# Finish of the last output tile in the final down projection: the closing contraction step moved to separate PSUM tiles, with half-width adds and stores

A Trainium2 kernel in Tile, reviewed for correctness before it was run.

## The reference

~~~python
import jax, jax.numpy as jnp
from jax import lax
import numpy as np
D_MODEL = 2048
BATCH = 1
SEQ = 256
DEPTH = 2
N_MIXERS = 2
N_ATTN_LAYERS = (DEPTH + N_MIXERS - 1) // N_MIXERS
N_RNN_LAYERS = DEPTH // N_MIXERS
GRID_W = 64
ROPE_THETA = 10000.0
HEAD_DIM = 128
N_Q_HEADS = D_MODEL // HEAD_DIM
N_KV_HEADS = 4
GQA_GROUP = N_Q_HEADS // N_KV_HEADS
Q_BLOCK = 128
ROPE_AXIS_DIM = HEAD_DIM // 2
ROPE_FREQS = ROPE_AXIS_DIM // 2
QKV_DIM = (N_Q_HEADS + 2 * N_KV_HEADS) * HEAD_DIM
D_RNN = D_MODEL
RNN_BLOCK_W = 256
RNN_BLOCKS = D_RNN // RNN_BLOCK_W
CONV_W = 4
CONV_LEFT = 2
CONV_RIGHT = CONV_W - 1 - CONV_LEFT
LRU_C = 8.0
D_FF = -(-8 * D_MODEL // (3 * 256)) * 256
EPS = 1e-6
kernel_name = "hybrid_axial_gqa_rglru_encoder"
def rms_norm(x, g):
    xf = x.astype(jnp.float32)
    y = xf * lax.rsqrt(jnp.mean(xf * xf, axis=-1, keepdims=True) + EPS)
    return (y * g.astype(jnp.float32)).astype(x.dtype)
def axial_rope_tables(seq_len):
    rows_n = seq_len // GRID_W
    freqs = ROPE_THETA ** (-jnp.arange(ROPE_FREQS, dtype=jnp.float32) / ROPE_FREQS)
    row_ang = jnp.arange(rows_n, dtype=jnp.float32)[:, None, None] * freqs
    col_ang = jnp.arange(GRID_W, dtype=jnp.float32)[None, :, None] * freqs
    shape = (rows_n, GRID_W, ROPE_FREQS)
    ang = jnp.stack([jnp.broadcast_to(row_ang, shape), jnp.broadcast_to(col_ang, shape)], axis=-2)
    ang = ang.reshape(seq_len, 2, ROPE_FREQS)
    return jnp.cos(ang), jnp.sin(ang)
def apply_axial_rope(x, cos, sin):
    xr = x.astype(jnp.float32).reshape(*x.shape[:-1], 2, 2, ROPE_FREQS)
    x1, x2 = xr[..., 0, :], xr[..., 1, :]
    c = cos[None, :, None]
    s = sin[None, :, None]
    out = jnp.stack([x1 * c - x2 * s, x2 * c + x1 * s], axis=-2)
    return out.reshape(x.shape).astype(x.dtype)
def attention_mixer(h, w_qkv, q_gain, k_gain, w_o, cos, sin):
    b, s, _ = h.shape
    qkv = h @ w_qkv
    q, k, v = jnp.split(qkv, [N_Q_HEADS * HEAD_DIM, (N_Q_HEADS + N_KV_HEADS) * HEAD_DIM], axis=-1)
    q = q.reshape(b, s, N_Q_HEADS, HEAD_DIM)
    k = k.reshape(b, s, N_KV_HEADS, HEAD_DIM)
    v = v.reshape(b, s, N_KV_HEADS, HEAD_DIM)
    q = apply_axial_rope(rms_norm(q, q_gain), cos, sin) * (HEAD_DIM ** -0.5)
    k = apply_axial_rope(rms_norm(k, k_gain), cos, sin)
    n_blocks = s // Q_BLOCK
    qb = q.reshape(b, n_blocks, Q_BLOCK, N_KV_HEADS, GQA_GROUP, HEAD_DIM).transpose(1, 0, 2, 3, 4, 5)
    def one_block(q_blk):
        sc = jnp.einsum('bqkgd,bskd->bkgqs', q_blk, k).astype(jnp.float32)
        p = jax.nn.softmax(sc, axis=-1).astype(v.dtype)
        return jnp.einsum('bkgqs,bskd->bqkgd', p, v)
    o = lax.map(one_block, qb)
    o = o.transpose(1, 0, 2, 3, 4, 5).reshape(b, s, N_Q_HEADS * HEAD_DIM)
    return o @ w_o
def depthwise_conv_centred(x, w, bias):
    y = lax.conv_general_dilated(
        x, w[:, None, :], window_strides=(1,), padding=[(CONV_LEFT, CONV_RIGHT)],
        dimension_numbers=('NWC', 'WIO', 'NWC'), feature_group_count=x.shape[-1])
    return y + bias
def block_diag_linear(x, w, bias):
    b, s, _ = x.shape
    xb = x.reshape(b, s, RNN_BLOCKS, RNN_BLOCK_W)
    return jnp.einsum('bsni,nij->bsnj', xb, w).reshape(b, s, D_RNN) + bias
def rg_lru(x, w_a, b_a, w_i, b_i, lam, reverse):
    xf = x.astype(jnp.float32)
    r = jax.nn.sigmoid(block_diag_linear(xf, w_a, b_a).astype(jnp.float32))
    i = jax.nn.sigmoid(block_diag_linear(xf, w_i, b_i).astype(jnp.float32))
    log_a = -LRU_C * r * jax.nn.softplus(-lam.astype(jnp.float32))
    a = jnp.exp(log_a)
    u = jnp.sqrt(-jnp.expm1(2.0 * log_a)) * (i * xf)
    def combine(e1, e2):
        a1, b1 = e1
        a2, b2 = e2
        return a1 * a2, a2 * b1 + b2
    _, hs = lax.associative_scan(combine, (a, u), axis=1, reverse=reverse)
    return hs
def recurrent_mixer(h, w_in, conv_w, conv_b, w_a, b_a, w_i, b_i, lam, w_out):
    xy = h @ w_in
    xb, yb = jnp.split(xy, 2, axis=-1)
    yb = jax.nn.gelu(yb, approximate=True)
    xb = depthwise_conv_centred(xb, conv_w, conv_b)
    h_fwd = rg_lru(xb, w_a[0], b_a[0], w_i[0], b_i[0], lam[0], reverse=False)
    h_bwd = rg_lru(xb, w_a[1], b_a[1], w_i[1], b_i[1], lam[1], reverse=True)
    out = (h_fwd + h_bwd).astype(h.dtype) * yb
    return out @ w_out
def swiglu(h, w_gate, w_up, w_down):
    return (jax.nn.silu(h @ w_gate) * (h @ w_up)) @ w_down
def setup_inputs(seed: int = 0) -> dict:
    key = jax.random.key(seed)
    ks = jax.random.split(key, 24)
    f32 = jnp.float32
    def nrm(k, shape, fan_in):
        return jax.random.normal(k, shape, f32) * (fan_in ** -0.5)
    def small(k, shape, scale=0.01):
        return jax.random.normal(k, shape, f32) * scale
    u = jax.random.uniform(ks[15], (N_RNN_LAYERS, 2, D_RNN), f32, minval=0.9, maxval=0.999)
    s_lam = u ** (1.0 / LRU_C)
    rnn_lambda = jnp.log(s_lam) - jnp.log1p(-s_lam)
    return {
        "x": jax.random.normal(ks[0], (BATCH, SEQ, D_MODEL), f32),
        "norm_mix": 1.0 + small(ks[1], (DEPTH, D_MODEL), 0.02),
        "norm_ffn": 1.0 + small(ks[2], (DEPTH, D_MODEL), 0.02),
        "attn_w_qkv": nrm(ks[3], (N_ATTN_LAYERS, D_MODEL, QKV_DIM), D_MODEL),
        "attn_q_gain": 1.0 + small(ks[4], (N_ATTN_LAYERS, HEAD_DIM), 0.02),
        "attn_k_gain": 1.0 + small(ks[5], (N_ATTN_LAYERS, HEAD_DIM), 0.02),
        "attn_w_o": nrm(ks[6], (N_ATTN_LAYERS, N_Q_HEADS * HEAD_DIM, D_MODEL), N_Q_HEADS * HEAD_DIM),
        "rnn_w_in": nrm(ks[7], (N_RNN_LAYERS, D_MODEL, 2 * D_RNN), D_MODEL),
        "rnn_conv_w": nrm(ks[8], (N_RNN_LAYERS, CONV_W, D_RNN), CONV_W),
        "rnn_conv_b": small(ks[9], (N_RNN_LAYERS, D_RNN)),
        "rnn_w_a": nrm(ks[10], (N_RNN_LAYERS, 2, RNN_BLOCKS, RNN_BLOCK_W, RNN_BLOCK_W), RNN_BLOCK_W),
        "rnn_b_a": small(ks[11], (N_RNN_LAYERS, 2, D_RNN)),
        "rnn_w_i": nrm(ks[12], (N_RNN_LAYERS, 2, RNN_BLOCKS, RNN_BLOCK_W, RNN_BLOCK_W), RNN_BLOCK_W),
        "rnn_b_i": small(ks[13], (N_RNN_LAYERS, 2, D_RNN)),
        "rnn_lambda": rnn_lambda,
        "rnn_w_out": nrm(ks[14], (N_RNN_LAYERS, D_RNN, D_MODEL), D_RNN),
        "ffn_w_gate": nrm(ks[16], (DEPTH, D_MODEL, D_FF), D_MODEL),
        "ffn_w_up": nrm(ks[17], (DEPTH, D_MODEL, D_FF), D_MODEL),
        "ffn_w_down": nrm(ks[18], (DEPTH, D_FF, D_MODEL), D_FF),
    }
def reference(x, norm_mix, norm_ffn, attn_w_qkv, attn_q_gain, attn_k_gain, attn_w_o,
              rnn_w_in, rnn_conv_w, rnn_conv_b, rnn_w_a, rnn_b_a, rnn_w_i, rnn_b_i,
              rnn_lambda, rnn_w_out, ffn_w_gate, ffn_w_up, ffn_w_down):
    seq_len = x.shape[1]
    cos, sin = axial_rope_tables(seq_len)
    for i in range(DEPTH):
        j = i // N_MIXERS
        h = rms_norm(x, norm_mix[i])
        if i % N_MIXERS == 0:
            mix = attention_mixer(h, attn_w_qkv[j], attn_q_gain[j], attn_k_gain[j], attn_w_o[j], cos, sin)
        else:
            mix = recurrent_mixer(h, rnn_w_in[j], rnn_conv_w[j], rnn_conv_b[j], rnn_w_a[j], rnn_b_a[j],
                                  rnn_w_i[j], rnn_b_i[j], rnn_lambda[j], rnn_w_out[j])
        x = x + mix
        x = x + swiglu(rms_norm(x, norm_ffn[i]), ffn_w_gate[i], ffn_w_up[i], ffn_w_down[i])
    return x
_drawn_inputs = setup_inputs
def setup_inputs(seed=0):
    import zlib
    import numpy as np
    out = dict(_drawn_inputs(seed))
    spreads = {}
    factors = {'norm_mix': 3.765,
     'norm_ffn': 2.669,
     'attn_q_gain': 8.0,
     'attn_k_gain': 8.0,
     'rnn_b_a': 44.938,
     'rnn_b_i': 32.626,
     'rnn_conv_b': 3.228}
    for name, (base, spread) in spreads.items():
        noise = np.random.default_rng([zlib.crc32(name.encode()), seed]).standard_normal(out[name].shape)
        drawn = base * np.exp(spread * noise) if base else spread * noise
        out[name] = __import__('jax').numpy.asarray(drawn.astype(out[name].dtype))
    for name, factor in factors.items():
        out[name] = (out[name] * factor).astype(out[name].dtype)
    return out
~~~

## The kernel before

This version passed the check below.

Parts that the change does not touch are left out, as marked.

~~~python
from contextlib import ExitStack
from functools import partial
import numpy as np
import concourse.bacc as bacc
import concourse.bass as bass
import concourse.tile as tile
from concourse import mybir
from concourse._compat import with_exitstack
from concourse.bass_utils import run_bass_kernel_spmd
F32 = mybir.dt.float32
F32R = mybir.dt.float32r
AF = mybir.ActivationFunctionType
ALU = mybir.AluOpType
AX = mybir.AxisListType
P = 128
S = 256
D = 2048
KT = D // P
NQ = 16
NKV = 4
GROUP = NQ // NKV
NBLK = 8
DFF = 5632
PARTS = [12, 16, 16]
THREE, TWO, SHORT = (1, 3, 5), (2, 5), 6
READY = 6
FOURTH, FOUR_STEPS, MORE = (3, 7), (1, 0, 3, 2, 5, 4, 7, 6), 7
FIRST_STEPS = (0, 1, 2, 4, 3, 6, 5, 7)
HALF = 8
WIDE = 512
NCOL = D // WIDE
FOUR = WIDE // P
COMMON = {"nsq", "nr", "nrt", "rsq_s", "nj", "ndg", "nrb"}
LOW = {"cb", "xc", "gl"}
EPS = 1e-6
LRU_C = 8.0
GRID_W = 64
WARM = 10
NORM = 31
FIRST = 6
KEY_SCALE = 20
KEY_TURN = (62, 68)
TURN_Q = (20, 40)
SCORES = (30, 38, 62, 70)
TURN_P = (16, 16, 20, 20)
VALUES = (62, 98)
GATE_BUFS = 4
WHEN = (18, 25, 32, 39, 42, 46, 50, 54, 58, 60, 62, 64, 66, 70, 74)
WHEN_FIRST = (28, 34, 38, 42) + WHEN[4:]
WHEN_LAST = (5, 9, 13, 17, 19, 20, 21, 24, 33, 34, 35, 36, 37, 38, 39, 40, 41, 42, 43)
PK = {}
# ... lines 52 to 58 left out
PKW = _o
PK0 = 32
AXES = [64 * a + 32 * h + f for h in range(2) for a in range(2) for f in range(32)]
@with_exitstack
def trunk(ctx, tc, w, out):
    nc = tc.nc
    act, dve, pool, pe, sync = nc.scalar, nc.vector, nc.gpsimd, nc.tensor, nc.sync
    cst = ctx.enter_context(tc.tile_pool(name="cst", bufs=1))
    wp = ctx.enter_context(tc.tile_pool(name="wp", bufs=3))
    xp = ctx.enter_context(tc.tile_pool(name="xp", bufs=16))
    tp = ctx.enter_context(tc.tile_pool(name="tp", bufs=2))
    scope = [tp]
    ps_a = ctx.enter_context(tc.tile_pool(name="ps_a", bufs=4, space=bass.MemoryType.PSUM))
    ps_m = ctx.enter_context(tc.tile_pool(name="ps_m", bufs=4, space=bass.MemoryType.PSUM))
    ffn_scope = ctx.enter_context(ExitStack())
    uid = [0]
    def nm(s):
        uid[0] += 1
        return f"{s}_{uid[0]}"
    def tmp(tag, shape=(P, S), dt=F32, bufs=2):
        pl = tp if tag in COMMON else scope[-2] if tag in LOW else scope[-1]
        return pl.tile(list(shape), dt, tag=tag, name=nm(tag), bufs=bufs)
    newest = {}
    def follow(i, j):
        tc.add_manual_dep(
# ... lines 84 to 88 left out
    line = {}
    def in_line(eng, i):
        if eng in line:
            if line[eng] is not None:
                follow(i, line[eng])
            line[eng] = i
        return i
    due = {}
    def not_after(i, ahead=3, eng="dve"):
        due.setdefault((taken[0] + ahead, eng), []).append(i)
    def settled(i, n, eng="dve"):
        for k in [k for k in due if k[0] <= n and k[1] == eng]:
            for j in due.pop(k):
                follow(i, j)
    def load_half(src, n, pieces=1, then=None, before=None):
        raw = wp.tile([P, HALF, P], F32, tag="raw", name=nm("raw"), bufs=6)
        hi = wp.tile([P, HALF, P], F32R, tag="hi", name=nm("hi"), bufs=5)
        lo = wp.tile([P, HALF, P], F32R, tag="lo", name=nm("lo"), bufs=5)
        for i in range(pieces):
            sl = slice(i * n // pieces, (i + 1) * n // pieces)
            newest["load"] = sync.dma_start(out=raw[:, sl, :], in_=src[:, sl, :])
        newest["raw"] = raw
        if then:
# ... lines 112 to 114 left out
        for i in range(pieces):
            sl = slice(i * n // pieces, (i + 1) * n // pieces)
            newest["tiles"] = hi, lo
            newest["cast"] = in_line("act", act.copy(hi[:, sl, :], raw[:, sl, :]))
            settled(newest["cast"], taken[0] - 1, "act")
            rest = in_line("dve", dve.tensor_tensor(lo[:, sl, :], raw[:, sl, :], hi[:, sl, :].bitcast(F32), ALU.subtract))
            settled(rest, taken[0] - 1)
        return [(hi[:, i, :], lo[:, i, :]) for i in range(n)]
# ... lines 123 to 129 left out
    def unit_seven(i):
        return THREE + (MORE,) if i in FOURTH else THREE
    def unit_plan(i):
        steps = FOUR_STEPS if i in FOURTH else range(KT // 2) if i else FIRST_STEPS
        return pair_plan(steps, 1 + max(steps.index(n) for n in unit_seven(i)))
    def down_plan(n, alone):
        if alone:
            return pair_plan(range(n), 0)
        return pair_plan(range(n), SHORT - 2 if n == SHORT else 1 + TWO[-1])
    seven_at, ffn_ends = [], []
    def down_seven(n, alone):
        return () if alone else THREE[:2] if n == SHORT else THREE
    def ffn_order(l, base):
        units = [wide(f"w_gate{l}"), wide(f"w_up{l}")]
        seq, i = [], 0
        def add(k, cols, forms):
            if k in forms:
                seven_at.append(base + len(seq))
            seq.extend(src[j + k] for src, j in cols)
        for p, n in enumerate(PARTS):
            for _ in range(n // FOUR):
                unit = i // (KT // 2)
# ... lines 152 to 154 left out
            down = wide(f"w_down{l}_{p}")
            for c in range(0, len(down), n):
                alone = l == 0 and p == len(PARTS) - 1 and c > 0
                for k, cols in down_plan(n // 2, alone):
                    add(k, [(down, c + n // 2 * j) for j in cols], down_seven(n // 2, alone))
        ffn_ends.append(base + len(seq))
        return seq
    def groups(name, *cols):
# ... lines 163 to 168 left out
    order += groups("w_o", *((i, c) for c in (2, 3) for i in steps))
    order += ffn_order(0, len(order))
    for b in range(-1, NBLK):
        xin = range(2 * b + 2, 2 * b + 4) if b + 1 < NBLK else []
        yin = range(KT + 2 * b, KT + 2 * b + 2) if b >= 0 else []
        both = [halves(w["w_in"][c], KT) for c in (*xin, *yin)]
        order += [t[i] for i in range(2) for t in both] if b < 0 else sum(both, [])
    order += groups("w_out", *((i, c) for i, cols in pair_plan(steps, READY) for c in cols))
    order += groups("w_out", *((i, c) for c in (2, 3) for i in steps))
    order += ffn_order(1, len(order))
    taken = [0]
    def half():
# ... lines 181 to 189 left out
        if n < KT:
            if v == 1 and i % 2 and i + 1 < KT // 2:
                load_x(2 * i + 2, 4)
            if v == 0:
# ... lines 194 to 208 left out
    def step():
        clock[0] += 1
        due = [i for i, (t, _) in enumerate(waiting) if t <= clock[0]]
        if due:
            waiting.pop(due[0])[1]()
# ... lines 214 to 216 left out
    def new_acc():
        return ps_a.tile([P, 2 * S], F32, tag="acc", name=nm("acc"))
    def token_half(accs, xs, k0):
        half()
        settle(2)
        hi, lo = (flat(t) for t in newest["tiles"])
        end = k0 + 2 == KT
        for k, a in ((0, 0), (1, 0), (0, 1), (1, 1)) if end else ((0, 0), (0, 1), (1, 0), (1, 1)):
            xh, xl = (xs[k0 + k][:, o + a * P : o + (a + 1) * P] for o in (0, S))
            for n, (x, wt) in enumerate(((xh, hi), (xh, lo), (xl, hi))):
                pe.matmul(
                    accs[a], x, wt[:, k, :], start=(k0 + k == 0 and n == 0), stop=(end and k == 1 and n == 2)
                )
            step()
            step()
    def project_tokens(xs):
        accs = [new_acc() for _ in range(2)]
        for k0 in range(0, len(xs), 2):
            token_half(accs, xs, k0)
        return accs
# ... lines 237 to 241 left out
    def settle(n=1):
        while owed and n:
            owed.pop(0)()
            n -= 1
    coming, ahead = [], []
    def fetch_next():
        if not coming:
            return
        src = order[coming.pop(0) + 1][0]
        t = fp[1].tile([P, HALF, P], F32, tag="sr", name=nm("sr"), bufs=2)
# ... lines 252 to 254 left out
    def seven_forms():
# ... lines 256 to 259 left out
        r1, w1 = flat(newest["raw"]), [flat(t) for t in newest["tiles"]]
        x = fp[1].tile([P, WIDE], F32, tag="wx", name=nm("wx"), bufs=1)
        xh, xl = (fp[1].tile([P, 3, WIDE], F32R, tag=n, name=nm(n), bufs=1) for n in ("wxh", "wxl"))
        sync.dma_start(out=x, in_=square(order[i + 1][0][:, :FOUR, :]))
        raw = ahead.pop(0)
        r2 = flat(raw)
        in_line("dve", dve.tensor_tensor(x, x, r1[:, 0, :], ALU.add))
        hi, lo = (wp.tile([P, HALF, P], F32R, tag=n, name=nm(n), bufs=5) for n in ("hi", "lo"))
        in_line("act", act.copy(hi, raw))
        in_line("act", act.copy(xh[:, 0, :], x))
        in_line("dve", dve.tensor_tensor(r1[:, 0, :], r2[:, 0, :], r1[:, 0, :], ALU.add))
        in_line("dve", dve.tensor_tensor(r1[:, 1, :], r1[:, 0, :], r1[:, 1, :], ALU.add))
        settled(in_line("dve", dve.tensor_tensor(lo, raw, hi[:].bitcast(F32), ALU.subtract)), taken[0] - 1)
        in_line("act", act.copy(xh[:, 1:, :], r1))
        in_line("dve", dve.tensor_tensor(xl[:, 0, :], x, xh[:, 0, :].bitcast(F32), ALU.subtract))
        in_line("dve", dve.tensor_tensor(xl[:, 1:, :], r1, xh[:, 1:, :].bitcast(F32), ALU.subtract))
        w2 = [flat(hi), flat(lo)]
        fetch_next()
        return [[t[:, k, :] for t in w] for w, k in ((w1, 0), (w1, 1), (w2, 0), (w2, 1), ((xh, xl), 0), ((xh, xl), 1), ((xh, xl), 2))]
    def x_forms(h0, h1, tag, behind=None):
        y = fp[0].tile([P, 8, P], F32, tag="tb", name=nm("tb"))
        for i, h in enumerate((h0, h1)):
            o, hi, lo = y[:, 2 * i : 2 * i + 2, :].rearrange("p a t -> p (a t)"), h[:, :S].bitcast(F32), h[:, S:].bitcast(F32)
            made = dve.tensor_tensor(o, hi, lo, ALU.add)
            if behind is not None:
                follow(made, behind)
        y4 = y[:].rearrange("p i (q t) -> p i q t", t=32)
        return rounded(y4, y4[:, :2], y4[:, 1:4:2], y4[:, 0], y4[:, 2], tag)
    def plain_forms(f, k, tag):
        y = fp[0].tile([P, 8, P], F32, tag="tb", name=nm("tb"))
        f = f[:].rearrange("p (h q) (k t) -> p k h q t", h=2, k=FOUR)
        y4 = y[:].rearrange("p i (q t) -> p i q t", t=32)
        return rounded(y4, f[:, k], f[:, k : k + 2, 1], f[:, k, 0], f[:, k + 1, 0], tag)
    def rounded(y, pair, other, first, second, tag):
        dve.tensor_tensor(y[:, 4:6], pair, other, ALU.subtract)
        dve.tensor_tensor(y[:, 6], first, y[:, 5], ALU.subtract)
        dve.tensor_tensor(y[:, 7], second, y[:, 6], ALU.subtract)
        y = y[:, 4:].rearrange("p i q t -> p i (q t)")
        t = fp[1].tile([P, 2, 4, P], F32R, tag=tag, name=nm(tag), bufs=1)
        act.copy(t[:, 0], y)
        dve.tensor_tensor(t[:, 1], y, t[:, 0].bitcast(F32), ALU.subtract)
        return [(t[:, 0, i, :], t[:, 1, i, :]) for i in (1, 2, 0, 3)]
    def project_pair(xs, forms, plan, middle, done, ready=None):
        banks = [[], []]
        begun = set()
        def bank(j, a):
            while len(banks[j]) <= a:
                banks[j].append(new_acc())
            return banks[j][a]
        def product(acc, x, wt, last=False):
            for i, (a, b) in enumerate(((x[0], wt[0]), (x[0], wt[1]), (x[1], wt[0]))):
                pe.matmul(acc, a, b, start=id(acc) not in begun, stop=last and i == 2)
                begun.add(id(acc))
            step()
            step()
        def tokens(k, a):
            return [xs[k][:, o + a * P : o + (a + 1) * P] for o in (0, S)]
        seven = [n for n, cols in plan if n in forms]
        for i, (n, cols) in enumerate(plan):
            if n in forms:
                s1, s2, s3, s4 = forms[n]
                b11, b21, t3, b22, t1, t2, t4 = seven_forms()
                settle(3)
                if n == seven[0]:
                    p1, q6, q5, q7 = (ps_m.tile([P, WIDE], F32, tag="pm", name=nm("pm")) for _ in range(4))
                last = n == seven[-1]
                product(p1, tokens(2 * n, 0), b11, last)
                product(bank(0, 0), tokens(2 * n + 1, 0), b21)
                product(bank(1, 0), s4, b22)
                product(q7, s3, t3, last)
                product(q5, s1, t1, last)
                product(q6, s2, t2, last)
                product(bank(0, 1), tokens(2 * n + 1, 1), t4)
                if last:
                    middle(p1, q5, q6, q7)
                continue
            if len(cols) == 1 and i and len(plan[i - 1][1]) == 2:
                settle(-1)
                if ready:
                    ready()
            end = n == plan[-1][0]
            for j in cols:
                half()
                if i:
                    settle(2 if len(owed) > 6 else 1)
                hi, lo = (flat(t) for t in newest["tiles"])
                for a in range(2):
                    for k in range(2):
                        product(bank(j, a), tokens(2 * n + k, a), (hi[:, k, :], lo[:, k, :]), end and k == 1)
                if end:
                    done(j, banks[j])
    def merge(p1, q5, q6, q7):
        g, u = (fp[1].tile([P, 2, WIDE], F32, tag=t, name=nm(t), bufs=1) for t in ("fg", "fu"))
        act.copy(g[:, 0, :], p1)
        dve.tensor_tensor(g[:, 1, :], q6, g[:, 0, :], ALU.subtract)
        dve.tensor_tensor(u[:, 0, :], q5, g[:, 1, :], ALU.add)
        dve.tensor_tensor(g[:, 1, :], q7, g[:, 1, :], ALU.subtract)
        dve.tensor_tensor(u[:, 1, :], u[:, 0, :], q7, ALU.subtract)
        return g, u
    def three(o, hi, lo, x, start, stop):
        pe.matmul(o, hi, x[:, :S], start=start, stop=False)
        pe.matmul(o, hi, x[:, S:], start=False, stop=False)
        pe.matmul(o, lo, x[:, :S], start=False, stop=stop)
    def sums(acc, wt, xs, k0):
        for k, (hi, lo) in enumerate(wt, k0):
            three(acc, hi, lo, xs[k], k == 0, k == len(xs) - 1)
            step()
    def project_sum(xs):
        bank = new_acc()
        for k0 in range(0, len(xs), HALF):
            sums(bank[:, :S], half(), xs, k0)
        return bank[:, :S], bank[:, S:]
    def project_two(xs, late):
        banks = [new_acc() for _ in range(2)]
        for t in banks:
            sums(t[:, :S], half(), xs, 0)
        rest = [half() for _ in range(2)]
        n = len(xs) - HALF - late
        for t, wt in zip(banks, rest):
            sums(t[:, :S], wt[:n], xs, HALF)
        for t, wt in zip(banks, rest):
            sums(t[:, :S], wt[n:], xs, HALF + n)
            yield t[:, :S], t[:, S:]
    def split(dst, src):
        i = dve.tensor_copy(dst[:, :S], src)
        newest["split"] = dve.tensor_tensor(dst[:, S:], src, dst[:, :S].bitcast(F32), ALU.subtract)
        return i
    x_tok = cst.tile([P, 2, NCOL, WIDE], F32, tag="x", name="x_tok")
    ident = cst.tile([P, P], F32, tag="ident", name="ident")
    pk = cst.tile([P, PKW], F32, tag="pk", name="pk")
    at = ctx.enter_context(ExitStack())
    ap = at.enter_context(tc.tile_pool(name="ap", bufs=2))
    scope.append(ap)
    xq = [ap.tile([P, 4, S], F32, tag=f"kv{k}", name=f"x{k}", bufs=1) for k in range(KT // 4)]
    x_sb = [xq[k // 4][:, k % 4, :] for k in range(KT)]
    cn = ap.tile([P, 2 * S], F32, tag="cn", name="cn", bufs=1)
    ones = cst.tile([P, P], F32, tag="ones", name="ones")
    gn = ap.tile([P, 2, P], F32, tag="gn", name="gn", bufs=1)
    act.dma_start(out=pk[:, :PK0], in_=w["pk"][:, :PK0])
    pool.memset(ones, 1.0)
    idle = ps_m.tile([P, P], F32, tag="pm", name=nm("pm"))
    for i in range(WARM):
        pe.matmul(idle, ones, ones, start=True, stop=True)
    def col(name, i):
        o = PK[name] + i
        return pk[:, o : o + 1]
    class Norm:
        def __init__(self, gname, gofs, seven=False):
            self.g = (gname, gofs)
            self.seven, self.forms = seven, {}
            self.xs = []
            self.sums = tmp("nsq", (P, 2, NCOL))
        def operand(self, x, wide=False):
            g = col(self.g[0], self.g[1] + len(self.xs))
            t = xp.tile([P, 2 * S], F32R, tag="xg", name=nm("xg"), bufs=16)
            hi, lo = (t[:, o : o + S] for o in (0, S))
# ... lines 416 to 421 left out
        def add(self, c):
            last = c == NCOL - 1
            parts = []
            fields = {}
            def first():
                for a in range(2):
                    act.activation(tmp("nj", (P, WIDE), mybir.dt.bfloat16, 1), x_tok[:, a, c, :], AF.Square, accum_out=self.sums[:, a, c : c + 1])
                if last and self.seven:
                    self.finish()
                fields["b"] = fp[0].tile([P, 2, FOUR, P], F32, tag="tb", name=nm("tb"))
                fields["f"] = fp[0].tile([P, 8, FOUR, 32], F32, tag="tf", name=nm("tf"))
                for a in range(2):
                    dve.transpose(fields["b"][:, a, :, :], x_tok[:, a, c, :])
            def copies(q):
                b, f = fields["b"], fields["f"]
                behind = None if last else [line.get(e) for e in ("act", "dve")]
                for i in range(4):
                    o, y = f[32 * i : 32 * i + 32, q::4, :, :], b[32 * q : 32 * q + 32, :, i, :]
                    n = (dve.tensor_copy if i % 2 else act.copy)(o, y.rearrange("p a (k t) -> p a k t", k=FOUR))
                    if behind and behind[i % 2] is not None:
                        follow(n, behind[i % 2])
            def operands():
                for k in range(FOUR):
                    self.operand(fields["f"][:, :, k, :], True)
                if last and not self.seven:
                    for e, i in zip(("act", "dve"), newest["operand"]):
                        not_after(i, 4, e)
                    self.finish()
                for n in THREE if self.seven else ():
                    if FOUR * c <= 2 * n < FOUR * c + FOUR:
                        self.forms[n] = x_forms(self.xs[2 * n], self.xs[2 * n + 1], f"nf{n}")
            owed.extend([first, *(partial(copies, q) for q in range(4)), operands])
            if last:
                settle(-1)
        def finish(self):
# ... lines 457 to 459 left out
            self.rt = rsqrt(ms, "nr")
            if not self.seven:
                self.spread()
        def spread(self):
            dg = tmp("ndg", bufs=1)
            for a in range(2):
                dve.tensor_scalar(dg[:, a * P : (a + 1) * P], ident, self.rt[:, a : a + 1], None, ALU.mult)
            def stage():
                pst = ps_m.tile([P, 2 * S], F32, tag="pm", name=nm("pm"))
                for a in range(2):
                    sl = slice(a * P, a * P + P)
                    pe.matmul(pst[:, sl], ones, dg[:, sl], start=True, stop=True)
                self.r = tmp("nrb", bufs=1)
                act.copy(self.r, pst[:, :S])
            later(NORM, stage)
    fp = []
    def open_ffn():
        fp[:] = [ffn_scope.enter_context(tc.tile_pool(name=nm(s), bufs=1)) for s in ("fq", "fp")]
    def rsqrt(v, tag):
        shape = v.shape
        r = tmp(tag, shape)
        t = tmp("rsq_t" if shape[1] == S else "rsq_s", shape)
        table_act(t, v, AF.Ln)
        table_act(r, t, AF.Exp, scale=-0.5)
        dve.tensor_tensor(t, v, r, ALU.mult)
        dve.scalar_tensor_tensor(t, t, -0.5, r, ALU.mult, ALU.mult)
        dve.scalar_tensor_tensor(r, t, 1.5, r, ALU.add, ALU.mult)
        return r
    def output(xs, norm, ready):
        def done(c, accs):
            for a, acc in enumerate(accs):
                y = x_tok[:, a, c, :]
                not_after(dve.tensor_tensor(y, y, acc, ALU.add))
            norm.add(c)
        project_pair(xs, {}, pair_plan(range(KT // 2), READY), None, done, ready)
        for c in (2, 3):
            done(c, project_tokens(xs))
    def down(n, xs, forms, norm=None, end=False):
        for c in (0, 2):
            def middle(*banks):
                g, u = merge(*banks)
                for j, t in enumerate((g, u)):
                    for a in range(2):
                        y = x_tok[:, a, c + j, :]
                        dve.tensor_tensor(y, y, t[:, a, :], ALU.add)
            def done(j, accs):
                for a in range(2):
                    m = 2 if end and c + j == NCOL - 1 else 1
                    for i in range(m):
                        sl = slice(i * WIDE // m, (i + 1) * WIDE // m)
                        y = x_tok[:, a, c + j, sl]
                        not_after(dve.tensor_tensor(y, y, accs[a][:, sl], ALU.add))
                        if end:
                            sync.dma_start(out=out[:, a, c + j, sl], in_=y)
                if norm is not None:
                    norm.add(c + j)
            alone = norm is not None and c > 0
            project_pair(xs, {} if alone else forms, down_plan(n // 2, alone), middle, done)
    prev = [None]
    def table_op(i):
        if prev[0] is not None:
            follow(i, prev[0])
        prev[0] = i
    def table_act(*a, **k):
        table_op(act.activation(*a, **k))
    def ln_exp_tables():
        table_op(act.preload_act_table_set("natural_log_exp_and_others"))
    ln_exp_tables()
    n0 = Norm("norm_mix", 0)
    def load_x(k0, n):
        a = k0 % 4
        sync.dma_start(out=xq[k0 // 4][:, a : a + n, :], in_=w["x"][:, k0 : k0 + n, :])
    def scale_x(i):
        for k in range(2 * i, 2 * i + 2):
            j = n0.operand(x_sb[k])
            if i:
                follow(j, newest["cast"])
    ebt = ap.tile([P, 2], F32, tag="ebt", name="ebt", bufs=1)
    msq = ap.tile([P, 2, 2], F32, tag="msq", name="msq", bufs=1)
    tabs = [ap.tile([P, 2, 2, P], F32, tag=f"rope{k}", name=f"rope{k}", bufs=1) for k in range(2)]
    r_t = []
    def load_tokens(a):
        follow(sync.dma_start(out=x_tok[:, a], in_=w["xt"][:, a]), newest["load"])
    def token_squares(a):
        for i in range(2):
            t, o = (v.rearrange("p c f -> p (c f)") for v in (x_tok[:, a, 2 * i : 2 * i + 2, :], xq[2 * a + i]))
            newest["cast"] = follow(act.activation(o, t, AF.Square, accum_out=msq[:, a, i : i + 1]), newest["cast"])
    def load_tables():
        sync.dma_start(out=cn, in_=w["cn"][:, : 2 * S])
        sync.dma_start(out=ident, in_=w["cn"][:, 2 * S :])
        sync.dma_start(out=gn, in_=w["gn"])
        act.mul(gn[:, 0, :], gn[:, 0, :], float(P) ** -0.5)
        for i, t in enumerate(tabs):
            g = gn[:, i : i + 1, :].broadcast_to([P, 4, P])
            dve.tensor_tensor(t[:].rearrange("p s a f -> p (s a) f"), cn[:].rearrange("p (s f) -> p s f", s=4), g, ALU.mult)
    def first_rms():
        ms = tmp("ms0", (P, 2), bufs=1)
        dve.tensor_tensor(ms, msq[:, :, 0], msq[:, :, 1], ALU.add)
        dve.tensor_scalar(ebt, ms, EPS / D, EPS * EPS, ALU.mult, ALU.add)
        dve.tensor_scalar(ms, ms, 1.0 / D, EPS, ALU.mult, ALU.add)
# ... lines 560 to 562 left out
    def squares(accs):
        ms = tmp("hms", (P, 2, FOUR))
        for a, acc in enumerate(accs):
            for h in range(FOUR):
                act.activation(tmp("hj", (P, P), mybir.dt.bfloat16, 1), heads(acc)[:, h, :], AF.Square, accum_out=ms[:, a, h : h + 1])
        return ms
    def rope(accs, tab):
        q = tmp("hq", (P, 2, WIDE))
        for a, acc in enumerate(accs):
            t = tmp("hb", (P, FOUR, 2, P // 2))
            c = tab[:, 0, a : a + 1, :].broadcast_to([P, FOUR, P])
            s = tab[:, 1, a : a + 1, :].broadcast_to([P, FOUR, P]).rearrange("p h (i f) -> p h i f", i=2)
            dve.tensor_tensor(heads(q[:, a, :]), heads(acc), c, ALU.mult)
            dve.tensor_tensor(t[:, :, ::-1, :], acc.rearrange("p (h i f) -> p h i f", h=FOUR, i=2), s, ALU.mult)
            dve.tensor_tensor(q[:, a, :], q[:, a, :], t[:].rearrange("p h i f -> p (h i f)"), ALU.add)
        return q
# ... lines 579 to 583 left out
    def turn_heads(src, i, dst):
        pst = ps_m.tile([P, 2, S], F32, tag="pm", name=nm("pm"))
        for h in range(2):
            for a in range(2):
                o = (2 * i + h) * P
                pe.transpose(pst[:, h, a * P : (a + 1) * P], src[:, a, o : o + P], ident)
        act.copy(dst[:, 0], pst)
        dve.tensor_tensor(dst[:, 1], pst, dst[:, 0].bitcast(F32), ALU.subtract)
    kT, vt = [], []
    def keys(accs):
# ... lines 594 to 601 left out
        for i in range(2):
            t = ap.tile([P, 2, 2, S], F32R, tag=f"kv{i}", name=f"kv{i}", bufs=1)
            kT.extend((t[:, 0, h, :], t[:, 1, h, :]) for h in range(2))
            later(KEY_TURN[i], partial(turn_heads, k, i, t))
    def values(accs):
        vt.extend(ap.tile([P, 2, WIDE], F32R, tag=f"kv{i}", name=f"kv{i}", bufs=1) for i in (2, 3))
        for a, acc in enumerate(accs):
            r = r_t[0][:, a : a + 1]
            act.activation(vt[0][:, a, :], acc, AF.Copy, scale=r)
            dve.scalar_tensor_tensor(vt[1][:, a, :], acc, r, vt[0][:, a, :].bitcast(F32), ALU.mult, ALU.subtract)
    kv = [[new_acc() for _ in range(2)], [ps_m.tile([P, WIDE], F32, tag="pm", name=nm("pm")) for _ in range(2)]]
    for k0 in range(0, KT, 2):
        for accs in kv:
            token_half(accs, n0.xs, k0)
            if k0 == KT - 2 and accs is kv[0]:
                keys(accs)
    later(FIRST, first_rms)
    later(FIRST + 1, partial(values, kv[1]))
    def attend(g, accs):
# ... lines 621 to 629 left out
        def scores(h):
            sc = ps_m.tile([P, 2, S], F32, tag="pm", name=nm("pm"))
            qt, kt = qs[h // 2], kT[g]
            for a in range(2):
                hi, lo = (qt[:, i, h % 2, a * P : (a + 1) * P] for i in range(2))
                for n, (x, y) in enumerate(((hi, kt[0]), (hi, kt[1]), (lo, kt[0]))):
                    pe.matmul(sc[:, a, :], x, y, start=n == 0, stop=n == 2)
            mx = tmp("mx", (P, 2))
            dve.tensor_reduce(mx, sc, AX.X, ALU.max, negate=True)
# ... lines 639 to 641 left out
            for a in range(2):
                o = slice(a, a + 1)
                table_act(pr[:, a, :], sc[:, a, :], AF.Exp, bias=mx[:, o], scale=f[:, a, h : h + 1], accum_out=sm[:, o])
            rs = tmp("rs", (P, 2))
# ... lines 646 to 648 left out
            def turn():
                pt = ps_m.tile([P, 2, S], F32, tag="pm", name=nm("pm"))
                for b in range(2):
                    for a in range(2):
                        pe.transpose(pt[:, b, a * P : (a + 1) * P], pr[:, a, b * P : (b + 1) * P], ident)
                p = pT[h] = tmp("pT", (P, 2, 2, S), F32R)
                act.copy(p[:, 0], pt)
                dve.tensor_tensor(p[:, 1], pt, p[:, 0].bitcast(F32), ALU.subtract)
            later(TURN_P[h], turn)
        def weigh(i):
            po = ps_m.tile([P, 2, S], F32, tag="pm", name=nm("pm"))
            for h in range(2):
                p = pT.pop(2 * i + h)
                for b in range(2):
                    hi, lo = (t[:, b, g * P : (g + 1) * P] for t in vt)
                    for n, (x, y) in enumerate(((hi, p[:, 0, b]), (hi, p[:, 1, b]), (lo, p[:, 0, b]))):
                        pe.matmul(po[:, h, :], x, y, start=b == 0 and n == 0, stop=b == 1 and n == 2)
            hi, lo = (dst[:, 2 * i : 2 * i + 2, o : o + S] for o in (0, S))
            act.copy(hi, po)
# ... lines 668 to 674 left out
    def act_tiles():
        return xp.tile([P, FOUR, 2 * S], F32R, tag="act", name=nm("act"), bufs=4)
# ... lines 677 to 679 left out
    for g in range(NKV):
        attend(g, project_tokens(n0.xs))
    sync.dma_start(out=pk[:, PK0:], in_=w["pk"][:, PK0:])
    cs = cst.tile([P, 32], F32, tag="cs", name="cs")
    ncs = cst.tile([P, 32], F32, tag="ncs", name="ncs")
# ... lines 685 to 710 left out
    def ffn(norm, nxt):
# ... lines 712 to 714 left out
        def unit(hid, hid_units, forms, parts, i):
            got = []
            def done(j, accs):
                g, u = got
                for a, acc in enumerate(accs):
                    if j == 0:
                        not_after(dve.tensor_tensor(g[:, a, :], acc, g[:, a, :], ALU.add))
                        table_act(g[:, a, :], g[:, a, :], AF.Silu, scale=norm.rt[:, a : a + 1])
                    else:
                        not_after(dve.tensor_tensor(u[:, a, :], acc, u[:, a, :], ALU.add))
                        dve.scalar_tensor_tensor(u[:, a, :], u[:, a, :], norm.rt[:, a : a + 1], g[:, a, :], ALU.mult, ALU.mult)
            fs = {n: norm.forms.get(n) for n in unit_seven(i)}
            def more():
                fs[MORE] = norm.forms[MORE] = x_forms(norm.xs[2 * MORE], norm.xs[2 * MORE + 1], f"nf{MORE}", line["dve"])
            if MORE in fs and not fs[MORE]:
                owed.extend([lambda: None] * 8 + [more])
            project_pair(norm.xs, fs, unit_plan(i), lambda *banks: got.extend(merge(*banks)), done)
            first = FOUR * len(hid_units)
            hid_units.append(i)
            kept = {}
            def transposes():
                kept["b"], kept["f"] = (fp[0].tile([P, 2 * FOUR, P], F32, tag=n, name=nm(n), bufs=1) for n in ("tb", "tf"))
# ... lines 737 to 743 left out
            def split_tiles():
# ... lines 745 to 747 left out
                made = act.copy(hi, f), dve.tensor_tensor(lo, f, hi.bitcast(F32), ALU.subtract)
                if parts == 2 * SHORT and len(hid) + FOUR == parts:
                    for e, n in zip(("act", "dve"), made):
                        in_line(e, n)
                hid.extend(h[:, k, :] for k in range(FOUR))
                for k, n in enumerate(THREE):
                    if n in down_seven(parts // 2, False) and first <= 2 * n < len(hid):
                        forms[n] = plain_forms(kept["f"], 2 * n - first, f"hf{k}")
            owed.extend([transposes, *(partial(copies, q) for q in range(4)), split_tiles])
        line.update(act=None, dve=None)
        for p, n in enumerate(PARTS):
            hid, units, forms = [], [], {}
            for i in range(n // FOUR):
                unit(hid, units, forms, n, sum(PARTS[:p]) // FOUR + i)
            last = p == len(PARTS) - 1
            if last and nxt is not None:
                ln_exp_tables()
            down(n, hid, forms, nxt if last else None, last and nxt is None)
        line.clear()
    nr = Norm("norm_mix", KT)
# ... lines 768 to 770 left out
    scope.extend([rt.enter_context(tc.tile_pool(name=s, bufs=2)) for s in ("rq", "rp")])
    def conv_branch(ct, accs):
        acc, run = accs
        b = tmp("cb", (P, S + 4))
        pool.memset(b[:, 0:2], 0.0)
        pool.memset(b[:, S + 2 : S + 4], 0.0)
        dve.tensor_tensor(b[:, 2 : S + 2], acc, nr.r, ALU.mult)
        xc = tmp("xc", bufs=4)
        i = act.activation(run, b[:, 0:S], AF.Identity, bias=col("conv_b", ct), scale=col("conv_w", ct))
        if ct < 2:
            not_after(i, 3, "act")
        for k in range(1, 4):
            o = xc if k == 3 else run
            dve.scalar_tensor_tensor(o, b[:, k : k + S], col("conv_w", KT * k + ct), run, ALU.mult, ALU.add)
        xs = tmp("xs", (P, 2 * S), F32R, bufs=4)
        i = split(xs, xc)
        if ct < 2:
            not_after(newest["split"], 3)
        return xc, xs
    def gelu_branch(ct):
        acc, y = project_sum(nr.xs)
        if ct >= KT - 2:
            y = tmp("gl")
# ... lines 794 to 809 left out
    class Block:
# ... lines 811 to 818 left out
        def gates(self, g):
            b = self.b
            hi, lo = gate_w.pop(4 * b + g)
            pst = ps_m.tile([P, 2 * S], F32, tag="pm", name=nm("pm"))
# ... lines 823 to 924 left out
def kernel(**inp):
# ... lines 926 to 961 left out
    w = {n: nc.dram_tensor(f"in_{n}_dram", a.shape, F32, kind="ExternalInput").ap() for n, a in arr.items()}
    out = nc.dram_tensor("out_0_dram", (P, 2, NCOL, WIDE), F32, kind="ExternalOutput").ap()
# ... lines 964 to 970 left out
~~~

## The change

The change shortens the end of the kernel, where the last output tile waits for its whole accumulation, then for its add and its store. The accumulator of token half 1, column 3 now closes one contraction step early and is added to the residual while the tensor engine works on the last step. That last step is computed as two 256-column groups in their own PSUM tiles. Each half is added and stored as soon as its six products are done, one half from the sync queue and one from the scalar queue.

~~~diff
--- before.py
+++ after.py
@@ -298,17 +298,19 @@
         t = fp[1].tile([P, 2, 4, P], F32R, tag=tag, name=nm(tag), bufs=1)
         act.copy(t[:, 0], y)
         dve.tensor_tensor(t[:, 1], y, t[:, 0].bitcast(F32), ALU.subtract)
         return [(t[:, 0, i, :], t[:, 1, i, :]) for i in (1, 2, 0, 3)]
-    def project_pair(xs, forms, plan, middle, done, ready=None):
+    def terms(x, wt):
+        return (x[0], wt[0]), (x[0], wt[1]), (x[1], wt[0])
+    def project_pair(xs, forms, plan, middle, done, ready=None, tail=None):
         banks = [[], []]
         begun = set()
         def bank(j, a):
             while len(banks[j]) <= a:
                 banks[j].append(new_acc())
             return banks[j][a]
         def product(acc, x, wt, last=False):
-            for i, (a, b) in enumerate(((x[0], wt[0]), (x[0], wt[1]), (x[1], wt[0]))):
+            for i, (a, b) in enumerate(terms(x, wt)):
                 pe.matmul(acc, a, b, start=id(acc) not in begun, stop=last and i == 2)
                 begun.add(id(acc))
             step()
             step()
@@ -343,10 +345,16 @@
                 if i:
                     settle(2 if len(owed) > 6 else 1)
                 hi, lo = (flat(t) for t in newest["tiles"])
                 for a in range(2):
+                    ops = [(tokens(2 * n + k, a), (hi[:, k, :], lo[:, k, :])) for k in range(2)]
+                    own = j and a and tail is not None
+                    if end and own:
+                        tail(bank(j, a), [t for o in ops for t in terms(*o)])
+                        continue
+                    stop = n == plan[-2][0] if own else end
                     for k in range(2):
-                        product(bank(j, a), tokens(2 * n + k, a), (hi[:, k, :], lo[:, k, :]), end and k == 1)
+                        product(bank(j, a), *ops[k], stop and k == 1)
                 if end:
                     done(j, banks[j])
     def merge(p1, q5, q6, q7):
         g, u = (fp[1].tile([P, 2, WIDE], F32, tag=t, name=nm(t), bufs=1) for t in ("fg", "fu"))
@@ -502,20 +510,27 @@
                     for a in range(2):
                         y = x_tok[:, a, c + j, :]
                         dve.tensor_tensor(y, y, t[:, a, :], ALU.add)
             def done(j, accs):
-                for a in range(2):
-                    m = 2 if end and c + j == NCOL - 1 else 1
-                    for i in range(m):
-                        sl = slice(i * WIDE // m, (i + 1) * WIDE // m)
-                        y = x_tok[:, a, c + j, sl]
-                        not_after(dve.tensor_tensor(y, y, accs[a][:, sl], ALU.add))
-                        if end:
-                            sync.dma_start(out=out[:, a, c + j, sl], in_=y)
+                for a in range(1 if end and c + j == NCOL - 1 else 2):
+                    y = x_tok[:, a, c + j, :]
+                    not_after(dve.tensor_tensor(y, y, accs[a], ALU.add))
+                    if end:
+                        sync.dma_start(out=out[:, a, c + j, :], in_=y)
                 if norm is not None:
                     norm.add(c + j)
+            def tail(acc, terms):
+                y = x_tok[:, 1, NCOL - 1, :]
+                dve.tensor_tensor(y, y, acc, ALU.add)
+                for i, eng in enumerate((sync, act)):
+                    sl = slice(i * S, (i + 1) * S)
+                    t = ps_m.tile([P, WIDE], F32, tag="pm", name=nm("pm"))[:, :S]
+                    for n, (a, b) in enumerate(terms):
+                        pe.matmul(t, a, b[:, sl], start=n == 0, stop=n == len(terms) - 1)
+                    dve.tensor_tensor(y[:, sl], y[:, sl], t, ALU.add)
+                    eng.dma_start(out=out[:, 1, NCOL - 1, sl], in_=y[:, sl])
             alone = norm is not None and c > 0
-            project_pair(xs, {} if alone else forms, down_plan(n // 2, alone), middle, done)
+            project_pair(xs, {} if alone else forms, down_plan(n // 2, alone), middle, done, None, tail if end and c else None)
     prev = [None]
     def table_op(i):
         if prev[0] is not None:
             follow(i, prev[0])
~~~

## The check

The check is the build for the chip, then a run in the instruction-level simulator with its race detector on. The run must end, and the outputs must be finite and agree with the reference within bounds. The ways it can end:

A. it passes
B. a data race: two accesses to the same memory (SBUF, PSUM or DRAM) that nothing orders, a PSUM bank conflict among them
C. a semaphore race: a wait that different increments can meet, or an increment or clear that is not ordered with a wait and can change what the wait sees
D. deadlock or hang: instructions wait on each other for ever, whether the build finds the cycle, the simulator stops, or the run times out
E. NaN or inf turns up in an output or on the way
F. wrong values: finite, but they differ from the reference by more than the check allows
G. a read of memory that was never written or still holds another tile's data, or an access out of bounds
H. the build refuses the kernel: no space, an operand or instruction that the hardware rules do not allow, or a check of the builder such as low-precision accumulation
I. the chip stops the program with an error

## The review, before the run

**When the new path runs.** `tail if end and c else None` is non-None only for the last layer's last part with `c == 2`. Inside `project_pair`, `own = j and a and tail is not None` restricts it to j=1, a=1, which is column `c + j = 3` and token half 1. `tail` hard-codes the same tile, `x_tok[:, 1, NCOL - 1, :]`. Other callers leave `tail` as None, so their `stop` reduces to `end`, as before.

**Closing the early group.** This place deserves the least trust, because `pair_plan` is not shown. The last part has 16 tiles, so `down_plan(8, False)` is `pair_plan(range(8), 6)`. Steps 0 to 5 are paired, then 6 and 7 run by single column. Single-column entries only order the products differently from paired ones if they go column by column, because the loop `for j in cols` already interleaves a pair. `alone` also needs that order. The plan therefore ends (6,(0,)), (7,(0,)), (6,(1,)), (7,(1,)), and `plan[-2][0]` is 6. The j=1, a=1 bank gets its stop at step 6, k=1, third product. Step 7 no longer writes it. The seven-product steps 1, 3 and 5 write banks (0,0), (1,0) and (0,1), never (1,1), so nothing reopens it.

**Arithmetic.** `ops` holds k=0 and k=1, and `terms` expands each to hi·hi, hi·lo and lo·hi. That gives six products, the same six that `product` issued. Each half tile runs all six over `b[:, sl]`. The Strassen contribution `u[:, 1, :]` was added to this x_tok tile in `middle` at step 5. Only the fp32 summation order changes.

**No tile lost or added twice.** `done` takes `range(1)` only for column 3 of the end call, so it handles a=0 there. `tail` handles a=1. Columns 0 to 2 still take both halves. All of `out` is stored once: `out[:, 1, 3, :]` comes as [0,256) from sync and [256,512) from act.

**PSUM space.** `ps_m` has four slots under tag `pm`. The last four users are p1, q6, q5 and q7 of this same pair, and `merge` reads them all at step 5. The two new tiles therefore find free slots without waiting on anything later, and no slot cycle appears. Each is allocated at `WIDE` fp32, a full 2 KiB bank. A `start` in one cannot clear the open bits of another group, which the Trainium skill's PSUM page describes as a clear over the whole bank. The vector engine reads one tile while the tensor engine writes the next in another bank.

**Ordering on `y`.** The whole-tile add, the half adds and the DMAs overlap by address, so Tile orders them. The first DMA reads columns 0 to 255 while the second half add writes 256 to 511, which is disjoint. The old code also stored halves this way.

**Operands.** Stationary operands are [128,128] F32R and moving operands [128,256] F32R. `three` already streams 256 columns of F32R. `act.dma_start` is already used for `pk`. A PSUM tile used only through a slice also appears in `project_sum`.

**Skipped bookkeeping.** `tail` calls no `step()`, so the clock loses four ticks in the final step. The visible `later` users are attention code and `spread`, and a seven-form norm does not call `spread`. No deferred work is visible that would need those ticks. The tail adds are not passed to `not_after`, but no later weight cast follows to be ordered behind them.

**Names.** The `terms` parameter shadows the helper only inside `tail`. `project_pair` still resolves the outer function.

**Uninitialised reads.** Both half tiles start with `start=n == 0` over exactly the 256 columns that are read.

Chances: A 93%, B 1%, C 0.5%, D 1%, E 0.5%, F 1.5%, G 1%, H 1%, I 0.5%.

Forecast: A

## The result

The version passed the check. It also gave the right result on a Trainium2 chip.

## Which parts matter

Each of these was run through the same check:

- the change without its part at lines 310 to 310 (from `for i, (a, b) in enumerate(((x[0], wt[0]), (x[0], wt[1]), (x[1], wt[0]`) of the kernel before: passed the check
- the change without its part at lines 506 to 517 (from `for a in range(2):`) of the kernel before: passed the check

## Why

**The new path runs for one tile only.** The call passes `tail if end and c else None`, so a tail exists only in the last `down` with `c == 2`. Inside `project_pair`, `own = j and a and tail is not None` leaves j=1, a=1, which is column 3, token half 1. This agrees with the hard-coded `y = x_tok[:, 1, NCOL - 1, :]`. Passing the tail for `c == 0` as well would have put column 1's sums into column 3.

**Each product lands once.** Before the change, step 7 put two `product` calls of three matmuls each into bank (1,1). Now `continue` skips them, and `tail` receives the same six pairs through `[t for o in ops for t in terms(*o)]`. Each half tile runs all six over `b[:, sl]`, with `sl` covering 0–255 and then 256–511. `done` is cut to `range(1 if end and c + j == NCOL - 1 else 2)`. Had it stayed at two halves, it would have added `accs[1]` to half 1 a second time and stored that.

**The half tiles start clean.** `start=n == 0` overwrites exactly the 256 columns that are later read. Without it, the Trainium skill's PSUM page says a matmul adds wherever an earlier matmul left the written bit set, so old data in the bank could have entered the sum.

**The banks are separate.** Each half takes a `[P, WIDE]` fp32 tile, a full 2 KiB bank, of tag `pm`. The vector engine can therefore read `acc`, or the first half, while the tensor engine writes another bank. A single shared bank would have forced Tile to serialise the two engines and lost the overlap.

**The slots are free.** `ps_m` has four. This pair's p1, q6, q5 and q7 fill them, and `merge` reads all four at the last seven-product step, earlier in code than `tail`. The waiter on a slot comes after its holder's last reader, so no cycle forms.

**Writes and stores of `y`.** The whole-tile add precedes both half adds, and each store follows its own half's add. The overlapping accesses are ordered by address. The first store (0–255) and the second add (256–511) are disjoint.

**What the runs show.** The full change passed and was right on a chip. Dropping lines 506 to 517 restores the old `done` and the old call, so `tail` stays None; that pass agrees with the code, in which the new `ops`/`stop` plumbing issues the same products and stop flags as before when there is no tail. Dropping line 310 only writes the `terms` tuple in place again. Neither run exercises a damaged tail.

**Not settled.** `stop = n == plan[-2][0] if own else end` closes the early group only if the next-to-last plan entry is step 6. That needs the single-column steps to go column by column, which `pair_plan`, left out above, decides. With the other order the entry would be step 7 and the group would get no stop. The skill's PSUM page reports that `last_mm` has no observable effect on trn2, so the chip result would not reveal this. Whether the simulator would object is not run. No timing is shown, so the gain is unknown.

## On a chip

The check already counts a PSUM bank conflict as a failure, so its pass covers, in the simulator, whether the vector engine's reads stay clear of the tensor engine's bank; on the chip a clash there would raise an error status. The run on a Trainium2 chip gave the right result, and the code's separate banks agree with that. Neither run shows the time saved.

## The review in hindsight

The forecast of A was right. The deciding steps were the count of the six products against the two skipped `product` calls, the match of `range(1)` in `done` with the half that `tail` takes, and the finding that the `pm` slots are released by `merge` before `tail` needs them.

One argument is weaker than it reads, and another could have been shorter. The plan's ending (6,(0,)), (7,(0,)), (6,(1,)), (7,(1,)) is an inference from callers, since `pair_plan` is left out; the review did call it the place of least trust. On deferred work, the remark that a seven-form norm does not call `spread` is right, but a shorter argument was at hand: in the last `down` the norm is None, so that call queues no norm work.

The review also did not note that `done` for half 0 of column 3 is traced after `tail`, because the a=1 trip comes before `done(j, banks[j])`. This is harmless to the result, though it may matter to the time the change aims at.

## What to carry to other kernels

When the last step of an accumulation is moved to another tile, count the products on both sides, and check that the old add and store skip exactly the part the new code takes. Give the split-off groups their own PSUM banks, start each with `start` on its first matmul, and check that the slots' earlier readers come before it in code. A missing stop flag may leave no trace on trn2, since `last_mm` has no observable effect there, so a correct result there does not prove the flag is placed right.
